# A change to a kernel

A Trainium2 kernel in Tile for eight cores. Each change is traced through the code before it is run; then its result is given, and at the end why.

## The inputs

From the reference program:

~~~python
D_MODEL = 1024
BATCH = 1
SEQ = 2048
DEPTH = 1
D_MIX = 2 * D_MODEL
D_SSD = D_MIX // 2
SSD_HEAD_DIM = 64
SSD_HEADS = D_SSD // SSD_HEAD_DIM
SSD_GROUPS = 2
HEADS_PER_GROUP = SSD_HEADS // SSD_GROUPS
D_STATE = 128
SSD_CONV = 4
CHUNK = 128
D_XBC = D_SSD + 2 * SSD_GROUPS * D_STATE
D_CF = D_MIX - D_SSD
CF_KERNEL = 31
D_FF = 4 * D_MODEL
D_IN_PROJ = D_SSD + D_XBC + SSD_HEADS + 2 * D_CF
EPS = 1e-5
kernel_name = "hymba_style_ssd_conformer_hybrid"
_first_inputs = setup_float32
_narrow_inputs = setup_float32
~~~

The reference program's inputs, by name, type and shape, before any split over the cores:

~~~text
x: bfloat16 [1, 2048, 1024]
c: bfloat16 [1, 1024]
w_ada: bfloat16 [1, 1024, 6144]
b_ada: bfloat16 [1, 6144]
norm_mix_w: bfloat16 [1, 1024]
w_in: bfloat16 [1, 1024, 4624]
conv_ssd_w: bfloat16 [1, 4, 1536]
conv_ssd_b: bfloat16 [1, 1536]
dt_bias: bfloat16 [1, 16]
a_log: bfloat16 [1, 16]
d_skip: bfloat16 [1, 16]
ssd_norm_w: bfloat16 [1, 1024]
conv_cf_w: bfloat16 [1, 31, 1024]
conv_cf_b: bfloat16 [1, 1024]
cf_ln_w: bfloat16 [1, 1024]
cf_ln_b: bfloat16 [1, 1024]
w_out: bfloat16 [1, 2048, 1024]
norm_mlp_w: bfloat16 [1, 1024]
w_mlp1: bfloat16 [1, 1024, 4096]
w_mlp2: bfloat16 [1, 4096, 1024]
norm_final_w: bfloat16 [1024]
~~~

## The kernel

This version passes the check below. Parts that the changes do not touch are left out, as marked.

~~~python
import contextlib
import random
import concourse.bass as bass
import concourse.tile as tile
from concourse import mybir
from concourse.kernels.custom_comms.operand import get_peer_info
from concourse.libnrt import ArmIdentity
F32 = mybir.dt.float32
BF = mybir.dt.bfloat16
AF = mybir.ActivationFunctionType
OP = mybir.AluOpType
AX = mybir.AxisListType
P = 128
D = 1024
KB = 8
T = 256
HALO = 4
UH = 32
UE = T + UH
TE = T + HALO
SEQ = 2048
DFF = 4096
NH = 16
EPS = 1e-5
GROUPS = [list(range(8))]
C_Z, C_XBC, C_DT, C_A, C_B, C_END = 0, 1024, 2560, 2576, 3600, 4624
def input_shard_spec():
    ax = ("core_a", "core_b", "hbm")
    return {
        "w_ada": (None, ax, None),
        "c": (None, ax),
    }
class Arena:
    def __init__(self, pool, limit):
        self.pool, self.limit, self.specs, self.off = pool, limit, {}, {}
    def want(self, name, shape, dtype, t0, t1, at=None):
        n = 1
        for s in shape[1:]:
            n *= s
        size = (n * mybir.dt.size(dtype) + 31) // 32 * 32
        self.specs[name] = (shape, dtype, t0, t1, size, at)
    def pack(self):
        fixed = [(n, v) for n, v in self.specs.items() if v[5] is not None]
        free = [(n, v) for n, v in self.specs.items() if v[5] is None]
        rng = random.Random(1)
        best = None
        for trial in range(400):
            if trial == 0:
                keys = {n: -v[4] for n, v in free}
            elif trial == 1:
                keys = {n: -v[4] * (v[3] - v[2] + 1) for n, v in free}
            else:
                keys = {n: -v[4] * (v[3] - v[2] + 20) ** rng.choice((0, 0.5, 1)) * rng.uniform(0.4, 1) for n, v in free}
            placed, offs, peak = [], {}, 0
            for name, (_, _, t0, t1, size, at) in fixed + sorted(free, key=lambda kv: keys[kv[0]]):
                off = at
                if off is None:
                    off = 0
                    for o, s, a, b in sorted(placed):
# ... lines 60 to 66 left out
                peak = max(peak, off + size)
            if best is None or peak < best[0]:
                best = (peak, offs)
        assert best[0] <= self.limit, (best[0], self.limit)
        self.off = best[1]
    def __call__(self, name):
        shape, dtype, _, _, _, _ = self.specs[name]
        return self.pool.tile(list(shape), dtype, name=name, tag=name, offset=self.off[name])
def kernel(tc, ins, outs):
# ... lines 76 to 78 left out
    V, S, G, PE, SY = nc.vector, nc.scalar, nc.gpsimd, nc.tensor, nc.sync
    with (
        tc.tile_pool(name="big", bufs=1) as big,
        tc.psum_pool(name="pmm", bufs=4) as pmm,
        tc.psum_pool(name="pr", bufs=2) as pr,
        tc.psum_pool(name="pt", bufs=2) as pt,
        tc.tile_pool(name="dram", bufs=1, space=bass.MemoryType.DRAM) as dram,
        contextlib.ExitStack() as stack,
    ):
        stack.enter_context(tc.manual_schedule(engines={mybir.EngineType.SP, mybir.EngineType.Pool, mybir.EngineType.DVE,
                                                       mybir.EngineType.Activation, mybir.EngineType.PE}))
        A = Arena(big, 207 * 1024)
        W = A.want
        W("wxbc", [P, KB, 1552], BF, 0, 39, at=0)
        W("wglu", [P, KB, 2048], BF, 0, 69, at=24832)
        W("wz", [P, KB, 1024], BF, 0, 84, at=24832 + 32768)
        for i in range(8):
            W(f"w1_{i}", [P, KB, 512], BF, 45 if i < 3 else 70 if i < 7 else 85, 139, at=i * 8192)
        W("wo0", [P, 8, 1024], BF, 0, 119, at=74240)
        W("wo1", [P, 8, 1024], BF, 0, 119, at=74240 + 16384)
        for i in range(4):
            W(f"w2_{i}", [P, 4, 1024], BF, 120, 159, at=74240 + i * 8192)
        for i in range(4, 8):
            W(f"w2_{i}", [P, 4, 1024], BF, 105, 159)
        W("identb", [P, P], BF, 0, 200)
        W("identf", [P, P], F32, 0, 200)
        W("onesb", [P, 4], BF, 0, 200)
        W("params", [P, 108], F32, 0, 200)
        W("scw", [P, 48], F32, 0, 24)
        W("hdb", [16, 2], BF, 0, 10)
        W("dskipb", [P, 8], BF, 0, 24)
        W("cin", [P, 1], BF, 0, 5)
        W("warm", [P, 1], F32, 0, 5)
        W("mod", [P, 48], F32, 0, 200)
        W("amlp", [P, 8], F32, 0, 200)
        W("gmix", [P, D], BF, 70, 130)
        W("gmlp", [P, D], BF, 70, 200)
        W("wf", [P, D], BF, 70, 200)
        W("xt", [P, 2, D], BF, 0, 16)
        W("xr", [P, 2, D], BF, 85, 130)
        W("x2", [P, 2, D], F32, 110, 200)
        W("mhalf", [P, 8], F32, 0, 200)
        W("epsc", [P, 1], F32, 0, 200)
        W("smallf", [P, 64], F32, 0, 200)
        W("halom", [P, 16], F32, 0, 12)
        W("zero", [P, 4, UH], BF, 0, 60)
        W("dskip", [P, 8], F32, 0, 74)
        W("hd", [16, 4], F32, 0, 18)
        W("prow", [56, P], BF, 0, 5)
        W("prowb", [52, P], BF, 0, 24)
        W("prow2", [48, P], BF, 0, 12)
        W("ca", [P, 8], F32, 0, 5)
        W("cab", [P, 2], BF, 0, 30)
        W("wada0", [P, 2048], BF, 0, 8)
        W("wada1", [P, 4096], BF, 0, 24)
        W("mp0", [P, 16], F32, 0, 10)
        W("mp1", [P, 32], F32, 0, 24)
        W("mr0", [P, 9, 16], F32, 0, 10)
        W("mr1", [P, 9, 32], F32, 0, 74)
        W("hml", [P, 1], F32, 0, 12)
        W("xh", [HALO, D], BF, 0, 10)
        W("sqj", [P, D], BF, 0, 10)
        W("xs", [P, 2, D], BF, 0, 10)
        W("xsh", [HALO, D], BF, 0, 10)
        W("hT", [P, KB, TE], BF, 10, 84)
        W("dtv", [16, T], F32, 12, 24)
        W("la", [16, T], F32, 12, 24)
        W("acs", [16, T], F32, 12, 24)
        W("wst", [16, T], F32, 12, 24)
        W("onesr", [16, T], F32, 0, 24)
        W("acs3", [80, T], BF, 0, 62)
        W("midb", [16, T], BF, 12, 24)
        W("dgd", [16, 16], F32, 12, 24)
        W("acsr", [16, T], F32, 12, 24)
        W("selc", [80, 16], BF, 0, 62)
        W("tokp", [P, 6, 16], F32, 12, 62)
        W("E", [P, NH, 384], BF, 33, 74)
        for i in range(2):
            W(f"seg{i}", [P, 2, 2, P], F32, 33, 62)
        W("EA", [P, NH, T], BF, 33, 90)
        W("Dt", [P, NH], F32, 12, 30)
        W("dgx", [P, 36, P], BF, 0, 24)
        for i in range(2):
            W(f"cva{i}", [P, T], F32, 15, 24)
        W("hm", [P, 16], F32, 0, 12)
        W("hhf", [P, 8, HALO], F32, 0, 14)
        W("xbT", [P, 12, 260], BF, 15, 24)
        W("xbS", [P, 12, T], BF, 15, 74)
        W("cbm", [P, 2, 384], BF, 25, 74)
        W("trim", [P, P], BF, 0, 30)
        W("btok", [P, 2, 2, P], BF, 25, 30)
        W("xdt", [P, 2, D], BF, 25, 74)
        W("xw", [P, 2, D], BF, 25, 30)
        W("pay", [P, 8, 132], BF, 25, 30)
        W("rcv", [P, 8, 132], BF, 25, 50)
        W("hs", [P, 8, P], F32, 33, 50)
        W("pre", [P, 8, P], BF, 33, 60)
        W("hin", [P, 8, P], BF, 33, 90)
        W("y1", [P, KB, T], BF, 33, 90)
        for i in range(2):
            W(f"th{i}", [P, T], F32, 33, 69)
        W("uT", [P, KB, T], BF, 33, 74)
        W("U4", [P, 32, 284], BF, 33, 74)
        W("ccr", [32, D], BF, 0, 18)
        W("sel16", [P, 16], F32, 0, 74)
        W("gmb", [P, 16], BF, 0, 74)
        W("grow", [16, P], BF, 33, 74)
        W("cw", [P, 256], F32, 0, 62)
        W("m32", [P, 32], BF, 0, 62)
        W("cfw", [P, 256, 32], BF, 0, 74)
        W("sz", [P, KB, T], BF, 70, 90)
        W("uu", [P, KB, 2, T], BF, 70, 90)
        W("mean", [P, T], BF, 75, 90)
        W("ucol", [P, 32], F32, 75, 90)
        W("ucb", [P, 4], BF, 75, 90)
        W("ycb", [P, 4], BF, 75, 112)
        W("ycol", [P, 32], F32, 75, 112)
        W("rstdu", [P, T], BF, 75, 90)
        W("ut", [P, KB, T], BF, 75, 90)
        W("uo", [P, KB, T], BF, 75, 119)
        W("yg", [P, KB, T], BF, 75, 112)
        W("ysq", [P, KB, T], BF, 75, 112)
        W("rstdy", [P, 2, T], BF, 75, 112)
        W("yo", [P, KB, T], BF, 75, 119)
        W("xs2", [P, 2, D], BF, 115, 135)
        W("sqj2", [P, D], BF, 115, 135)
        W("h2T", [P, KB, T], BF, 115, 139)
# ... lines 206 to 223 left out
        def ps(pool, shape, dtype=F32):
            tag = {id(pmm): "mm", id(pr): "r", id(pt): "t"}[id(pool)]
            tp_n[0] += 1
            return pool.tile(list(shape), dtype, tag=tag, name=f"{tag}{tp_n[0]}")
        SYNC = mybir.DependencyInfo(mybir.DependencyClass.Sync, mybir.DependencyReason.DATA)
        bulk_q = []
        def bulk(dst, src):
            ins_ = SY.dma_start(out=dst, in_=src)
            if len(bulk_q) >= 3:
                tc.add_manual_dep(ins_.ins, bulk_q[-3].ins.name, SYNC, reason="paced load")
            bulk_q.append(ins_)
            return ins_
        identf = A("identf")
        G.memset(identf[:], 0.0)
        G.affine_select(out=identf[:], in_=identf[:], compare_op=OP.not_equal, fill=1.0,
                        base=0, pattern=[[-1, P]], channel_multiplier=1)
        @contextlib.contextmanager
        def exchange(dst):
            with tc.collective(replica_groups=GROUPS, shared_outs=[dst], sems=1) as cc:
                def send(src, **kw):
                    inc = cc.remote_dma_broadcast_einops(dst, src, remote_sem=cc.sems[0], **kw)
                    cc.wait_inc(cc.sems[0], inc, acquire=[dst])
                yield send
        def mod_partial(wt, nblk):
            pm = ps(pt, [P, nblk])
            for j in range(nblk):
                PE.matmul(pm[:, j:j + 1], lhsT=wt[:, j * P:(j + 1) * P], rhs=cab[:, 0:1], start=True, stop=True)
            return pm
        mr0 = A("mr0")
        first_exchange = contextlib.ExitStack()
        send = first_exchange.enter_context(exchange(mr0[:, 0:8, :]))
        identb = A("identb")
        V.tensor_copy(identb[:], identf[:])
        smallf = A("smallf")
        V.memset(smallf[:, 0:4], 1.0)
# ... lines 259 to 279 left out
        sel16 = A("sel16")
        V.tensor_reduce(out=sel16[:], in_=identf[:].rearrange("p (r q) -> p q r", q=16), axis=AX.X, op=OP.add)
        trim = A("trim")
        G.memset(trim[:], 1.0)
        G.affine_select(out=trim[:], in_=trim[:], compare_op=OP.is_ge, fill=0.0,
                        base=0, pattern=[[1, P]], channel_multiplier=-1)
# ... lines 286 to 290 left out
        ca, cin = A("ca"), A("cin")
        SY.dma_start(out=cin[:], in_=ins["c"].rearrange("o k -> k o"), allow_slow_non_contiguous=True)
        pid_s = nc.sync.partition_id()
        pid_v = nc.vector.partition_id()
# ... lines 295 to 299 left out
        PO = {}
# ... lines 301 to 306 left out
        def load_prm(eng, lst):
            for nm, r, cnt in lst:
                dst = prow[r:r + cnt, :] if r < 56 else prowb[r - 56:r - 56 + cnt, :]
                eng.dma_start(out=dst, in_=ins[nm][0, :].rearrange("(b p) -> b p", p=P))
        warm = A("warm")
        V.memset(warm[:], 0.0)
        S.activation(out=warm[:], in_=warm[:], func=AF.Exp)
        S.activation(out=ca[:, 0:1], in_=cin[:], func=AF.Tanh, scale=0.5)
        xt = A("xt")
        xh = A("xh")
        for t in range(2):
            SY.dma_start(out=xt[:, t, :], in_=x[0, bass.ds(pid_s * T + t * P, P), :])
        SY.dma_start(out=xh[:], in_=x[0, bass.ds((pid_s * T + (SEQ - HALO)) % SEQ, HALO), :])
        hml = A("hml")
        V.tensor_copy(hml[:], halom[:, bass.ds(pid_v, 1)])
# ... lines 322 to 328 left out
        SY.dma_start(out=prow2[:], in_=ins["conv_ssd_w"][0].rearrange("k (b p) -> (k b) p", p=P))
        V.tensor_scalar(out=ca[:, 1:2], in0=ca[:, 0:1], scalar1=0.5, scalar2=0.5, op0=OP.mult, op1=OP.add)
        cab = A("cab")
        V.tensor_tensor(out=cab[:, 0:1], in0=ca[:, 1:2], in1=cin[:], op=OP.mult)
        params = A("params")
        scw = A("scw")
        mod = A("mod")
        def warm_pe(n, cols, pool=pmm):
            pw = ps(pool, [P, 512])
            for _ in range(n):
                PE.matmul(pw[:, 0:cols], lhsT=wada0[:, 0:P], rhs=wada0[:, 0:cols], start=True, stop=True)
        def mod_finish(nblk, mr, lo):
            V.tensor_reduce(out=mod[:, lo:lo + nblk], in_=mr[:].rearrange("p r j -> p j r"), axis=AX.X, op=OP.add)
        mp0 = A("mp0")
        ms_copy = S.copy(mp0[:], mod_partial(wada0, 16)[:])
        warm_pe(3, 512)
        send(mp0[:], repeat="R p f -> S p R f")
        first_exchange.close()
        for j, nm in enumerate(("dt_bias", "a_log")):
            SY.dma_start(out=hdb[:, j:j + 1], in_=ins[nm][0, :].rearrange("(h o) -> h o", o=1),
                         allow_slow_non_contiguous=True)
        load_prm(SY, prm[2:4])
        first = bulk(wxbc[:, :, 1024:1280], w3[:, :, C_XBC + 1024:C_XBC + 1280])
        tc.add_manual_dep(first.ins, ms_copy.ins.name, SYNC, reason="behind the first exchange")
# ... lines 353 to 360 left out
        ud = [dram.tile([n * P, UE], BF, name=f"ud{b}") for b, n in enumerate((4, 2, 2))]
# ... lines 362 to 364 left out
        for hh in range(2):
            SY.dma_start(
                out=dskipb[hh * 64:(hh + 1) * 64, :],
                in_=ins["d_skip"][0, :].rearrange("(b h) -> h b", h=2)[hh:hh + 1, :].broadcast_to([64, 8]),
                allow_slow_non_contiguous=True)
        for q in range(4):
            for b, c0 in ((1, C_B), (0, C_A)):
                bulk(wglu[:, :, b * D + q * 256:b * D + (q + 1) * 256], w3[:, :, c0 + q * 256:c0 + (q + 1) * 256])
        for q in range(4):
            bulk(wz[:, :, q * 256:(q + 1) * 256], w3[:, :, q * 256:(q + 1) * 256])
        wo = [A("wo0"), A("wo1")]
        wov = ins["w_out"][0].rearrange("(kb p) c -> p kb c", p=P)
        def load_wo(i, qs):
            for q in qs:
                bulk(wo[i][:, 2 * q:2 * q + 2, :], wov[:, 8 * i + 2 * q:8 * i + 2 * q + 2, :])
        load_wo(1, range(4))
        load_wo(0, range(2))
        xs, xsh = A("xs"), A("xsh")
        sqj = A("sqj")
        ss = smallf
        def rstd_cols(dst, src, n, p=P):
            V.tensor_scalar(out=dst, in0=src, scalar1=EPS, scalar2=None, op0=OP.add)
            G.tensor_tensor(out=dst, in0=dst, in1=mhalf[0:p, 0:n], op=OP.pow)
        V.scalar_tensor_tensor(out=sqj[:], in0=xt[:, 0, :], scalar=1.0 / D, in1=xt[:, 0, :], op0=OP.mult, op1=OP.mult,
                               accum_out=ss[:, 0:1])
        S.activation(out=xs[:, 1, 0:512], in_=xt[:, 1, 0:512], func=AF.Square, scale=1.0 / 32, accum_out=ss[:, 1:2])
        rstd_cols(ss[:, 4:5], ss[:, 0:1], 1)
        V.scalar_tensor_tensor(out=sqj[:, 512:D], in0=xt[:, 1, 512:D], scalar=1.0 / D, in1=xt[:, 1, 512:D],
                               op0=OP.mult, op1=OP.mult, accum_out=ss[:, 3:4])
        S.activation(out=xsh[:], in_=xh[:], func=AF.Square, scale=1.0 / 32, accum_out=ss[0:HALO, 2:3])
        warm_pe(1, 512)
        pp = ps(pr, [P, 56], BF)
        PE.transpose(pp[:], prow[:], identb[0:56, 0:56])
        V.tensor_copy(params[:, 0:56], pp[:])
        V.tensor_copy(mr0[:, 8, :], pp[:, 0:16])
        pp2 = ps(pr, [P, 48], BF)
        PE.transpose(pp2[:], prow2[:], identb[0:48, 0:48])
        V.scalar_tensor_tensor(out=ss[:, 5:6], in0=ss[:, 1:2], scalar=EPS, in1=ss[:, 3:4], op0=OP.add, op1=OP.add)
        G.tensor_tensor(out=ss[:, 5:6], in0=ss[:, 5:6], in1=mhalf[:, 0:1], op=OP.pow)
        V.tensor_scalar(out=xs[:, 0, :], in0=xt[:, 0, :], scalar1=ss[:, 4:5], scalar2=None, op0=OP.mult)
        V.tensor_scalar(out=ss[0:HALO, 6:7], in0=ss[0:HALO, 2:3], scalar1=EPS, scalar2=None, op0=OP.add)
        G.tensor_tensor(out=ss[0:HALO, 6:7], in0=ss[0:HALO, 6:7], in1=mhalf[0:HALO, 0:1], op=OP.pow)
        G.tensor_tensor(out=ss[0:HALO, 6:7], in0=ss[0:HALO, 6:7], in1=hml[0:HALO, :], op=OP.mult)
        V.tensor_scalar(out=xs[:, 1, :], in0=xt[:, 1, :], scalar1=ss[:, 5:6], scalar2=None, op0=OP.mult)
        warm_pe(10, 128)
        KA, KV = (0, 1, 3, 6), (2, 4, 5, 7)
        pxs = [ps(pmm, [P, 4, T], BF) for _ in range(2)]
        pxh = ps(pr, [P, KB, HALO], BF)
        def x_view(k):
            return pxs[0][:, KA.index(k), :] if k in KA else pxs[1][:, KV.index(k), :]
        def x_cols(k, t):
            cs = slice(k * P, (k + 1) * P)
            if t < 0:
                PE.transpose(pxh[:, k, :], xsh[:, cs], identb[0:HALO, 0:HALO])
            else:
                PE.transpose(x_view(k)[:, t * P:(t + 1) * P], xs[:, t, cs], identb[:])
        for k in range(KB):
            x_cols(k, 0)
        for k in range(KB):
            x_cols(k, 1)
        mod_finish(16, mr0, 0)
        amlp, hm, hhf = A("amlp"), A("hm"), A("hhf")
        V.scalar_tensor_tensor(out=mod[:, 8:16], in0=mod[:, 8:16], scalar=1.0,
                               in1=params[:, PO["norm_mix_w"]:PO["norm_mix_w"] + 8], op0=OP.add, op1=OP.mult)
        V.tensor_scalar(out=hm[:, 0:8], in0=mod[:, 0:8], scalar1=hml[:], scalar2=None, op0=OP.mult)
        hT = A("hT")
        V.tensor_scalar(out=xsh[:], in0=xh[:], scalar1=ss[0:HALO, 6:7], scalar2=None, op0=OP.mult)
        for k in range(KB):
            x_cols(k, -1)
        warm_pe(1, 256, pr)
        def halo_cols():
            for j, (op, by) in enumerate(((OP.mult, mod[:, 8:16]), (OP.add, hm[:, 0:8]))):
                V.tensor_tensor(out=(hT if j else hhf)[:, :, 0:HALO], in0=(hhf if j else pxh)[:],
                                in1=by.unsqueeze(2).broadcast_to([P, KB, HALO]), op=op)
        halo_cols()
        for k in KA:
            S.activation(out=hT[:, k, HALO:TE], in_=x_view(k), func=AF.Identity, scale=mod[:, 8 + k:9 + k],
                         bias=mod[:, k:k + 1])
        V.tensor_copy(scw[:], pp2[:])
        dgx = A("dgx")
        PEM = [8, 9, 10, 11, 0, 2, 4, 6, 7]
        scm = scw[:].rearrange("p (k m) -> p m k", m=12)
        for i, m in enumerate(PEM):
            G.tensor_tensor(out=dgx[:, 4 * i:4 * i + 4, :], in0=identb[:].unsqueeze(1).broadcast_to([P, 4, P]),
                            in1=scm[:, m, :].unsqueeze(2).broadcast_to([P, 4, P]), op=OP.mult)
        for k in KV:
            V.tensor_scalar(out=hT[:, k, HALO:TE], in0=x_view(k), scalar1=mod[:, 8 + k:9 + k], scalar2=mod[:, k:k + 1],
                            op0=OP.mult, op1=OP.add)
        V.tensor_copy(hd[:, 0:2], hdb[:])
        S.activation(out=hd[:, 2:3], in_=hd[:, 1:2], func=AF.Exp)
        pdt = ps(pt, [16, T])
        xorder = [8, 9, 10, 11, 1, 0, 3, 2, 5, 4, 6, 7]
        pa2 = [ps(pmm, [P, 260]) for _ in range(2)]
        for k in range(KB):
            for j in range(2):
                m = xorder[j]
                PE.matmul(pa2[j][:], lhsT=wxbc[:, k, m * P:(m + 1) * P], rhs=hT[:, k, :],
                          start=(k == 0), stop=(k == KB - 1))
        xbT, xbS = A("xbT"), A("xbS")
        cb0 = PO["conv_ssd_b"]
        tokp = A("tokp")
        cva = [A("cva0"), A("cva1")]
        def xbc_proj(m, pa=None, between=None):
            if pa is None:
                pa = ps(pmm, [P, 260])
                for k in range(KB):
                    PE.matmul(pa[:], lhsT=wxbc[:, k, m * P:(m + 1) * P], rhs=hT[:, k, :],
                              start=(k == 0), stop=(k == KB - 1))
            if between:
                between()
            if m not in PEM:
                cv = cva[m // 2 % 2]
                V.tensor_scalar(out=cv[:], in0=pa[:, 1:1 + T], scalar1=scw[:, m:m + 1], scalar2=None, op0=OP.mult)
                for k in range(1, 4):
                    V.scalar_tensor_tensor(out=cv[:], in0=pa[:, 1 + k:1 + k + T], scalar=scw[:, k * 12 + m:k * 12 + m + 1],
                                           in1=cv[:], op0=OP.mult, op1=OP.add)
                S.activation(out=xbS[:, m, :], in_=cv[:], func=AF.Silu, bias=params[:, cb0 + m:cb0 + m + 1])
            elif m % 2:
                S.copy(xbT[:, m, :], pa[:])
            else:
                V.tensor_copy(xbT[:, m, :], pa[:])
        for j in range(2):
            xbc_proj(xorder[j], pa2[j])
        for k in range(KB):
            PE.matmul(pdt[:], lhsT=wxbc[:, k, 1536:1552], rhs=hT[:, k, HALO:TE], start=(k == 0), stop=(k == KB - 1))
        dtv, la, acs, wst = (A(n) for n in ("dtv", "la", "acs", "wst"))
        S.activation(out=dtv[:], in_=pdt[:], func=AF.Softplus, bias=hd[:, 0:1])
        V.tensor_scalar(out=la[:], in0=dtv[:], scalar1=hd[:, 2:3], scalar2=-1.0, op0=OP.mult, op1=OP.mult)
        V.tensor_tensor_scan(out=acs[:], data0=onesr[:], data1=la[:], initial=0.0, op0=OP.mult, op1=OP.add)
        acsr, mid = A("acsr"), A("midb")
        Dt, dgd = A("Dt"), A("dgd")
        S.activation(out=wst[:], in_=acs[:], func=AF.Exp, scale=-1.0, bias=acs[:, T - 1:T])
        V.tensor_scalar(out=dgd[:], in0=identf[0:16, 0:16], scalar1=acs[:, T - 1:T], scalar2=None, op0=OP.mult)
        pid_a = nc.scalar.partition_id()
        def xbc_conv(m):
            if m not in PEM:
                return
            pc = ps(pr, [P, T])
            for k in range(4):
                PE.matmul(pc[:], lhsT=dgx[:, PEM.index(m) * 4 + k, :], rhs=xbT[:, m, 1 + k:1 + k + T],
                          start=(k == 0), stop=(k == 3))
            S.activation(out=xbS[:, m, :], in_=pc[:], func=AF.Silu, bias=params[:, cb0 + m:cb0 + m + 1])
        for m in xorder[2:4]:
            xbc_proj(m)
        V.tensor_copy(acs3[0:16, :], acs[:])
        V.tensor_tensor(out=acsr[:], in0=acs[:], in1=acs3[0:16, :], op=OP.subtract)
        V.tensor_tensor(out=wst[:], in0=wst[:], in1=dtv[:], op=OP.mult)
        V.tensor_copy(acs3[32:48, :], acsr[:])
        V.tensor_copy(mid[:], acsr[:])
        V.tensor_tensor(out=acs3[64:80, :], in0=acsr[:], in1=mid[:], op=OP.subtract)
        def dt_rows():
            pD = ps(pt, [P, 16])
            PE.matmul(pD[:], lhsT=onesr[:, 0:P], rhs=dgd[:], start=True, stop=True)
            S.activation(out=Dt[:], in_=pD[:], func=AF.Exp)
            ptk = ps(pr, [P, 6, 16])
            for j, src in enumerate((acs, dtv, wst)):
                for t in range(2):
                    PE.transpose(ptk[:, 2 * j + t, :], src[:, t * P:(t + 1) * P], identf[0:16, 0:16])
            V.tensor_scalar(out=tokp[:, 0:2, :], in0=ptk[:, 0:2, :], scalar1=-1.0, scalar2=None, op0=OP.mult)
            V.tensor_copy(tokp[:, 2:6, :], ptk[:, 2:6, :])
        cw = A("cw")
        cwq = cw[:].rearrange("p (b q g) -> p b q g", q=4, g=8)
        def cw_copies():
            pcw = ps(pt, [P, 8, 32], BF)
            for b in range(8):
                PE.transpose(pcw[:, b, :], ccr[:, b * P:(b + 1) * P], identb[0:32, 0:32])
            for s in range(4):
                for q in range(4):
                    src = pcw[32 * q:32 * q + 32].rearrange("p b (g s) -> p b g s", s=4)[:, :, :, s]
                    S.copy(cwq[32 * s:32 * s + 32, :, q, :], src)
        cfw = A("cfw")
        def cfw_build(lo, hi):
            for h in range(lo, hi):
                G.tensor_tensor(out=cfw[:, h * 16:(h + 1) * 16, :],
                                in0=m32[:].unsqueeze(1).broadcast_to([P, 16, 32]),
                                in1=cw[:, h * 16:(h + 1) * 16].unsqueeze(2).broadcast_to([P, 16, 32]), op=OP.mult)
        for n_, m in enumerate(xorder):
            if n_ == 4:
                pp3 = ps(pr, [P, 52], BF)
                PE.transpose(pp3[:], prowb[:], identb[0:52, 0:52])
                V.tensor_copy(params[:, 56:108], pp3[:])
            if n_ >= 4:
                xbc_proj(m, between=dt_rows if n_ == 4 else None)
            if n_ == 7:
                cw_copies()
# ... lines 550 to 552 left out
        with exchange(mr1[:, 0:8, :]) as send:
            cfw_build(0, 8)
            V.tensor_copy(mp1[:], mod_partial(wada1, 32)[:])
            V.tensor_copy(mr1[:, 8, :], params[:, 16:48])
            send(mp1[:], repeat="R p f -> S p R f")
        for m in xorder[8:]:
# ... lines 559 to 561 left out
        btok = A("btok")
        pbt = ps(pt, [P, 4, P], BF)
        for g in range(2):
            for t in range(2):
                PE.transpose(pbt[:, 2 * g + t, :], xbS[:, 8 + g, t * P:(t + 1) * P], identb[:])
        V.tensor_copy(btok[:].rearrange("p g t n -> p (g t) n"), pbt[:])
        xdt, xw = A("xdt"), A("xw")
# ... lines 569 to 571 left out
        for t in range(2):
            pxt = ps(pmm, [P, D], BF)
            for b in range(8):
                PE.transpose(pxt[:, b * P:(b + 1) * P], xbS[:, b, t * P:(t + 1) * P], identb[:])
            pxts.append(pxt)
        def xscaled(dst, t, j):
            V.tensor_tensor(out=dst[:, t, :].rearrange("p (h d) -> p h d", d=64),
                            in0=pxts[t][:].rearrange("p (h d) -> p h d", d=64),
                            in1=tokp[:, j + t, :].unsqueeze(2).broadcast_to([P, 16, 64]), op=OP.mult)
        for t in range(2):
            xscaled(xw, t, 4)
        E, EA = A("E"), A("EA")
        segs = [A("seg0"), A("seg1")]
        y1 = A("y1")
        def e_rows(hp):
            pR = ps(pr, [P, 2, T])
            for j in range(2):
                h = 2 * hp + j
                PE.matmul(pR[:, j, :], lhsT=selc[:, h:h + 1].broadcast_to([80, P]), rhs=acs3[:], start=True, stop=True)
            sg = segs[hp % 2]
            for j in range(2):
                h = 2 * hp + j
                for t in range(2):
                    V.tensor_scalar(out=sg[:, j, t, :], in0=pR[:, j, t * P:(t + 1) * P],
                                    scalar1=tokp[:, t, h:h + 1], scalar2=0.0, op0=OP.add, op1=OP.min)
            return pR
        def e_exps(hp, pR):
            S.activation(out=EA[:, 2 * hp:2 * hp + 2, :], in_=pR[:], func=AF.Exp)
            for j in range(2):
                h = 2 * hp + j
                S.activation(out=E[:, h, P:T], in_=pR[:, j, P:T], func=AF.Exp, bias=tokp[:, 0, h:h + 1])
            S.activation(out=E[:, 2 * hp:2 * hp + 2, :].rearrange("p h (b l) -> p h b l", l=P)[:, :, 0:3:2, :],
                         in_=segs[hp % 2][:], func=AF.Exp)
        def y_weights(hp):
            g = hp // 4
            V.tensor_tensor(out=E[:, 2 * hp:2 * hp + 2, :], in0=E[:, 2 * hp:2 * hp + 2, :],
                            in1=cbm[:, g:g + 1, :].broadcast_to([P, 2, 384]), op=OP.mult)
        def y_diag(hp):
            py = ps(pt, [P, T])
            for j in range(2):
                h = 2 * hp + j
                rows = slice(64 * j, 64 * j + 64)
                PE.matmul(py[rows, :], lhsT=xdt[:, 0, h * 64:(h + 1) * 64], rhs=E[:, h, 0:T],
                          start=True, stop=False)
                PE.matmul(py[rows, P:T], lhsT=xdt[:, 1, h * 64:(h + 1) * 64], rhs=E[:, h, T:384],
                          start=False, stop=True)
            V.scalar_tensor_tensor(out=y1[:, hp, :], in0=xbS[:, hp, :], scalar=dskip[:, hp:hp + 1],
                                   in1=py[:], op0=OP.mult, op1=OP.add)
        uT = A("uT")
        ths = [A("th0"), A("th1")]
# ... lines 622 to 624 left out
        def load_w1(idx):
            for i in idx:
                w1[i] = A(f"w1_{i}")
                for h in range(2):
                    bulk(w1[i][:, 4 * h:4 * h + 4, :], w1v[:, 4 * h:4 * h + 4, i * 512:(i + 1) * 512])
        def u4_write(b, lo, hi):
            SY.dma_start(out=ud[b][:].rearrange("(i p) n -> p i n", p=P)[:, :, UH:UE], in_=uT[:, lo:hi, :])
            for arm in tc.SwitchCoreId([mybir.EngineType.Pool], n=512):
# ... lines 633 to 635 left out
                if rank < 7:
                    to = get_peer_info(arm.pa, by_rank[rank + 1].pa)
                    hc.remote_dma_fused([bass.RemoteDMATransfer(
                        dma_engine_mask=to.peer_dma_mask,
# ... lines 640 to 642 left out
                if rank:
                    hc.wait_inc(hc.sems[b], get_peer_info(by_rank[rank - 1].pa, arm.pa).peer_dma_mask.bit_count(),
                                acquire=[ud[b][:, 0:UH]])
        def u4_load(b, lo, hi):
            src = ud[b][:].rearrange("(g c) n -> c g n", c=32)
            for s in range(4):
                SY.dma_start(out=U4[32 * s:32 * s + 32, 4 * lo:4 * hi, :], in_=src[:, :, s + 1:s + 285])
        def ssd_scan():
# ... lines 651 to 654 left out
            for j in range(1, 7):
                nxt = hs[:, j + 1, :]
                G.tensor_tensor(out=nxt.rearrange("p (h c) -> p h c", h=2), in0=hs[:, j, :].rearrange("p (h c) -> p h c", h=2),
                                in1=dec[:, j, :].unsqueeze(2).broadcast_to([P, 2, 64]), op=OP.mult)
                G.tensor_tensor(out=nxt, in0=nxt, in1=rcv[:, j, 0:P], op=OP.add)
            G.tensor_copy(pre[:, 1:8, :], hs[:, 1:8, :])
            inc = hc.remote_dma_broadcast_einops(hin[:], pre[:], remote_sem=hc.sems[3], rearrange="R p S f -> S p R f")
            hc.wait_inc(hc.sems[3], inc, acquire=[hin[:]])
        def glu_mm(i):
            pa = ps(pmm, [P, T])
            pb = ps(pmm, [P, T])
            for k in range(KB):
                PE.matmul(pb[:], lhsT=wglu[:, k, D + i * P:D + (i + 1) * P], rhs=hT[:, k, HALO:TE],
                          start=(k == 0), stop=(k == KB - 1))
            for k in range(KB):
                PE.matmul(pa[:], lhsT=wglu[:, k, i * P:(i + 1) * P], rhs=hT[:, k, HALO:TE],
                          start=(k == 0), stop=(k == KB - 1))
            return pa, pb
        for t in range(2):
            xscaled(xdt, t, 2)
        gmb, grow = A("gmb"), A("grow")
        gates = dram.tile([16, P], BF, name="gates")
        pR = e_rows(0)
        pab = glu_mm(0)
        with exchange(rcv[:]) as send:
            cfw_build(8, 10)
            for g in range(2):
                pS = ps(pr if g else pt, [P, 512])
                for t in range(2):
                    PE.matmul(pS[:], lhsT=btok[:, g, t, :], rhs=xw[:, t, g * 512:(g + 1) * 512],
# ... lines 685 to 688 left out
        for g in range(2):
            pcb = ps(pt, [P, 384])
            Bt, Ct = xbS[:, 8 + g, :], xbS[:, 10 + g, :]
            PE.matmul(pcb[:, 0:T], lhsT=Bt[:, 0:P], rhs=Ct[:], start=True, stop=True)
            PE.matmul(pcb[:, T:384], lhsT=Bt[:, P:T], rhs=Ct[:, P:T], start=True, stop=True)
            V.tensor_tensor(out=cbm[:, g, 0:P], in0=pcb[:, 0:P], in1=trim[:], op=OP.mult)
            V.tensor_copy(cbm[:, g, P:T], pcb[:, P:T])
# ... lines 696 to 700 left out
        for i in range(8):
            if i:
                pab = glu_mm(i)
            pa, pb = pab
            th = ths[i % 2]
            S.activation(out=th[:], in_=pb[:], func=AF.Tanh, scale=0.5)
            if i < 7:
                pR = e_rows(i + 1)
            V.scalar_tensor_tensor(out=uT[:, i, :], in0=th[:], scalar=1.0, in1=pa[:], op0=OP.add, op1=OP.mult)
            if i < 7:
                e_exps(i + 1, pR)
            if i == 6:
                pgt = ps(pt, [16, P], BF)
                PE.transpose(pgt[:], gmb[:], identb[:])
                V.tensor_copy(grow[:], pgt[:])
            if i == 3:
# ... lines 717 to 720 left out
            if i == 7:
# ... lines 722 to 727 left out
                for j, dst in enumerate((gmix, gmlp)):
                    SY.dma_start(out=dst[:], in_=gates[8 * j:8 * j + 8, :].rearrange("(o b) p -> o (b p)", o=1).broadcast_to([P, D]))
                load_wo(0, range(2, 4))
                load_w1(range(0, 3))
# ... lines 732 to 734 left out
            if i == 4:
                mod_finish(32, mr1, 16)
                V.scalar_tensor_tensor(out=amlp[:], in0=mod[:, 32:40], scalar=1.0,
                                       in1=params[:, PO["norm_mlp_w"]:PO["norm_mlp_w"] + 8], op0=OP.add, op1=OP.mult)
                for j, c0 in enumerate((16, 40)):
                    V.tensor_copy(gmb[:, 8 * j:8 * j + 8], mod[:, c0:c0 + 8])
            if i >= 2:
                y_diag(i - 2)
        for hp in range(8):
            g = hp // 4
            G.tensor_tensor(out=EA[:, 2 * hp:2 * hp + 2, :], in0=EA[:, 2 * hp:2 * hp + 2, :],
                            in1=xbS[:, 10 + g:11 + g, :].broadcast_to([P, 2, T]), op=OP.mult)
        load_w1(range(3, 7))
        sz, uu = A("sz"), A("uu")
        ccb = PO["conv_cf_b"]
        def z_block(i):
            pz = ps(pmm, [P, T])
            for k in range(KB):
                PE.matmul(pz[:], lhsT=wz[:, k, i * P:(i + 1) * P], rhs=hT[:, k, HALO:TE],
                          start=(k == 0), stop=(k == KB - 1))
            S.activation(out=sz[:, i, :], in_=pz[:], func=AF.Silu)
        def cf_block(i):
            pc = ps(pmm, [P, T])
            for g in range(8):
                for q in range(4):
                    PE.matmul(pc[32 * q:32 * q + 32, :], lhsT=cfw[:, (i * 4 + q) * 8 + g, :],
                              rhs=U4[:, i * 4 + q, 4 * g:4 * g + T], start=(g == 0), stop=(g == 7))
            S.activation(out=uu[:, i, 0, :], in_=pc[:], func=AF.Identity, bias=params[:, ccb + i:ccb + i + 1])
            V.tensor_tensor(out=uu[:, i, 1, :], in0=uu[:, i, 0, :], in1=uu[:, i, 0, :], op=OP.mult)
        yg, ysq, rstdy, yo = A("yg"), A("ysq"), A("rstdy"), A("yo")
        sn = PO["ssd_norm_w"]
        yc, ycb, ucb = A("ycol"), A("ycb"), A("ucb")
        def y_off(hp):
            py = ps(pr, [P, T])
            for j in range(2):
                h = 2 * hp + j
                PE.matmul(py[64 * j:64 * j + 64, :], lhsT=hin[:, hp, 64 * j:64 * j + 64], rhs=EA[:, h, :],
                          start=True, stop=True)
            V.tensor_tensor(out=y1[:, hp, :], in0=y1[:, hp, :], in1=py[:], op=OP.add)
            G.tensor_tensor(out=yg[:, hp, :], in0=y1[:, hp, :], in1=sz[:, hp, :], op=OP.mult)
        def y_square(hp):
            V.tensor_tensor(out=ysq[:, hp:hp + 4, :], in0=yg[:, hp:hp + 4, :], in1=yg[:, hp:hp + 4, :], op=OP.mult)
        def y_stats(g):
            pyc = ps(pt, [P, 2])
            for t in range(2):
                for i in range(4):
                    PE.matmul(pyc[:, t:t + 1], lhsT=ysq[:, 4 * g + i, t * P:(t + 1) * P],
                              rhs=onesb[:, 1:2], start=(i == 0), stop=(i == 3))
            c0 = 4 * g
            V.tensor_scalar(out=yc[:, c0:c0 + 2], in0=pyc[:], scalar1=EPS, scalar2=None, op0=OP.add)
            G.tensor_tensor(out=ycb[:, 2 * g:2 * g + 2], in0=yc[:, c0:c0 + 2], in1=mhalf[:, 0:2], op=OP.pow)
        def y_out(g):
            c0 = 4 * g
            pyb = ps(pt, [P, T])
            for t in range(2):
                PE.matmul(pyb[:, t * P:(t + 1) * P], lhsT=ycb[:, 2 * g + t:2 * g + t + 1].broadcast_to([P, P]),
                          rhs=identb[:], start=True, stop=True)
            S.copy(rstdy[:, g, :], pyb[:])
            for i in range(4 * g, 4 * g + 4):
                V.scalar_tensor_tensor(out=yo[:, i, :], in0=yg[:, i, :], scalar=params[:, sn + i:sn + i + 1],
                                       in1=rstdy[:, g, :], op0=OP.mult, op1=OP.mult)
        uc = A("ucol")
# ... lines 797 to 799 left out
        def u_stats():
            pst = ps(pt, [P, 4])
            for t in range(2):
                for j in range(2):
# ... lines 804 to 808 left out
            V.tensor_tensor(out=uc[:, 6:8], in0=uc[:, 2:4], in1=uc[:, 4:6], op=OP.subtract)
            V.tensor_scalar(out=uc[:, 6:8], in0=uc[:, 6:8], scalar1=0.0, scalar2=EPS, op0=OP.max, op1=OP.add)
            V.tensor_copy(ucb[:, 0:2], uc[:, 0:2])
            G.tensor_tensor(out=ucb[:, 2:4], in0=uc[:, 6:8], in1=mhalf[:, 0:2], op=OP.pow)
        def u_rows():
            pbc = ps(pt, [P, 2, T])
            for j in range(2):
                for t in range(2):
                    c0 = 2 * j + t
                    PE.matmul(pbc[:, j, t * P:(t + 1) * P], lhsT=ucb[:, c0:c0 + 1].broadcast_to([P, P]), rhs=identb[:],
                              start=True, stop=True)
            V.tensor_copy(mean[:], pbc[:, 0, :])
            S.copy(rstdu[:], pbc[:, 1, :])
        def u_out(i):
            V.tensor_tensor(out=ut[:, i:i + 2, :], in0=uu[:, i:i + 2, 0, :],
                            in1=mean[:].unsqueeze(1).broadcast_to([P, 2, T]), op=OP.subtract)
            V.tensor_tensor(out=ut[:, i:i + 2, :], in0=ut[:, i:i + 2, :],
                            in1=rstdu[:].unsqueeze(1).broadcast_to([P, 2, T]), op=OP.mult)
            for j in (i, i + 1):
                S.activation(out=uo[:, j, :], in_=ut[:, j, :], func=AF.Silu, scale=params[:, lw + j:lw + j + 1],
                             bias=params[:, lb + j:lb + j + 1])
        y_diag(6)
        z_block(0)
        y_diag(7)
        for i in range(8):
            cf_block(i)
        SY.dma_start(out=wf[:], in_=ins["norm_final_w"].rearrange("(o d) -> o d", o=1).broadcast_to([P, D]))
        y_off(0)
        z_block(1)
# ... lines 838 to 861 left out
        def wout(t, n, half, lo=0, hi=8):
            src = uo if half else yo
            for kb in range(lo, hi):
                PE.matmul(acc[t, n][:], lhsT=src[:, kb, t * P:(t + 1) * P],
                          rhs=wo[half][:, kb, n * 512:(n + 1) * 512], start=(half == 1 and kb == 0),
                          stop=(half == 0 and kb == 7))
# ... lines 868 to 881 left out
        def load_w2(idx):
            for i in idx:
                w2[i] = A(f"w2_{i}")
                for h in range(2):
                    bulk(w2[i][:, 2 * h:2 * h + 2, :], w2v[:, i * 4 + 2 * h:i * 4 + 2 * h + 2, :])
# ... lines 887 to 889 left out
        FS = 13
        def mlp1(f, ts):
            pf = ps(pmm, [P, ts.stop - ts.start])
            for k in range(KB):
                PE.matmul(pf[:], lhsT=w1[f // 4][:, k, (f % 4) * P:(f % 4 + 1) * P], rhs=h2T[:, k, ts],
                          start=(k == 0), stop=(k == KB - 1))
            S.activation(out=hr[:, f % 4, ts], in_=pf[:], func=AF.Relu)
            V.tensor_tensor(out=hff[:, f, ts], in0=hr[:, f % 4, ts], in1=hr[:, f % 4, ts], op=OP.mult)
        def x2_add(t, n):
            cs = slice(n * 512, (n + 1) * 512)
            V.tensor_tensor(out=x2[:, t, cs], in0=acc[t, n][:], in1=gmix[:, cs], op=OP.mult)
            V.tensor_tensor(out=x2[:, t, cs], in0=x2[:, t, cs], in1=xr[:, t, cs], op=OP.add)
        def x2_sq(t, n):
            cs = slice(n * 512, (n + 1) * 512)
            S.activation(out=sqj2[:, cs], in_=x2[:, t, cs], func=AF.Square, scale=1.0 / 32,
                         accum_out=ss[:, 24 + 2 * t + n:25 + 2 * t + n])
        def x2_norm(t):
            V.tensor_tensor(out=ss[:, 8 + t:9 + t], in0=ss[:, 24 + 2 * t:25 + 2 * t], in1=ss[:, 25 + 2 * t:26 + 2 * t], op=OP.add)
            S.activation(out=ss[:, 10 + t:11 + t], in_=ss[:, 8 + t:9 + t], func=AF.Sqrt, bias=epsc[:, 0:1])
            V.reciprocal(out=ss[:, 10 + t:11 + t], in_=ss[:, 10 + t:11 + t])
            V.tensor_scalar(out=xs2[:, t, :], in0=x2[:, t, :], scalar1=ss[:, 10 + t:11 + t], scalar2=None, op0=OP.mult)
# ... lines 911 to 965 left out
        def gate_w2(eng, k):
            wk = w2[k // 4][:, k % 4, :]
            eng.tensor_tensor(out=wk, in0=wk, in1=gmlp[:], op=OP.mult)
# ... lines 969 to 972 left out
        G.tensor_tensor(out=x2hl[:, 1, :], in0=x2b[2][:], in1=x2hl[:, 0, :], op=OP.subtract)
# ... lines 974 to 997 left out
        def mm_half(n):
            a2 = ps(pmm, [P, 512])
            cs = slice(n * 512, (n + 1) * 512)
            for k in range(32):
                PE.matmul(a2[:], lhsT=hff[:, k, 0:P], rhs=w2[k // 4][:, k % 4, cs],
                          start=(k == 0), stop=(k == 31))
            return a2
        def add_half(n, a2):
            cs = slice(n * 512, (n + 1) * 512)
            V.tensor_tensor(out=mo[:, cs], in0=a2[:], in1=x2[:, 0, cs], op=OP.add)
            S.activation(out=sqj2[:, cs], in_=mo[:, cs], func=AF.Square, scale=1.0 / 32, accum_out=ss[:, 16 + n:17 + n])
        def mm_part(u, k0, k1, a3):
            t0, nt, nq = pieces[u]
            nc_ = D // nq
            if u == 2 and k0 == 0:
                for i in range(2):
                    PE.matmul(a3[:], lhsT=identb[:], rhs=x2hl[:, i, :], start=(i == 0), stop=False)
            for k in range(k0, k1):
                for q in range(nq):
                    PE.matmul(a3[nt * q:nt * q + nt, :], lhsT=hff[:, k, P + t0:P + t0 + nt],
                              rhs=w2[k // 4][:, k % 4, nc_ * q:nc_ * q + nc_], start=(k == 0 and u < 2), stop=(k == 31))
        def add_part(u, a3):
            nq = pieces[u][2]
            src = a3
            if u < 2:
                src = mo1[u]
                V.tensor_tensor(out=src[:], in0=a3[:], in1=x2b[u][:], op=OP.add)
            S.activation(out=sqj2[:, 0:D // nq], in_=src[:], func=AF.Square, scale=1.0 / 32,
                         accum_out=ss[:, 32 + u:33 + u])
            return src
        def sum_part(u, src):
            nq = pieces[u][2]
            pq = ps(pt, [P, 1])
            PE.matmul(pq[:], lhsT=swp[nq][:], rhs=ss[:, 32 + u:33 + u], start=True, stop=True)
            S.activation(out=ss[:, 36 + u:37 + u], in_=pq[:], func=AF.Sqrt, bias=epsc[:, 0:1])
            V.reciprocal(out=ss[:, 36 + u:37 + u], in_=ss[:, 36 + u:37 + u])
            V.scalar_tensor_tensor(out=ob1[u][:], in0=src[:], scalar=ss[:, 36 + u:37 + u], in1=wfq[nq][:],
                                   op0=OP.mult, op1=OP.mult)
        ov = out[0].rearrange("(r t p) d -> t p r d", t=2, p=P)
        def store_p():
            SY.dma_start(out=ov[0, :, 0, :], in_=ob[:])
            for r0, r1 in ((0, 4), (4, 7)):
                SY.dma_start(out=ov[0, :, r0 + 1:r1 + 1, :], in_=oall0[:, r0:r1, :])
        def part_slots(u, r):
            _, nt, nq = pieces[u]
            nc_ = D // nq
            return [(ob1[u][nt * q:nt * q + nt, :], oal1[u][:, r, nc_ * q:nc_ * q + nc_]) for q in range(nq)]
        def store_part(u):
            t0, nt, nq = pieces[u]
            od = out[0].rearrange("(r t p) d -> t p r d", t=2, p=P)[1, t0:t0 + nt]
            def own(q):
                (S if u == 2 else SY).dma_start(out=od[:, 0, D // nq * q:D // nq * (q + 1)], in_=ob1[u][nt * q:nt * q + nt, :])
            for q in range(nq - (u == 1)):
                own(q)
            SY.dma_start(out=od[:, 1:8, :], in_=oal1[u][:])
            if u == 1:
                own(nq - 1)
        SP, ACT = mybir.EngineType.SP, mybir.EngineType.Activation
# ... lines 1056 to 1059 left out
        V.tensor_tensor(out=ss[:, 21:22], in0=ss[:, 16:17], in1=ss[:, 17:18], op=OP.add)
        S.activation(out=ss[:, 22:23], in_=ss[:, 21:22], func=AF.Sqrt, bias=epsc[:, 0:1])
        V.reciprocal(out=ss[:, 22:23], in_=ss[:, 22:23])
        V.scalar_tensor_tensor(out=ob[:], in0=mo[:], scalar=ss[:, 22:23], in1=wf[:], op0=OP.mult, op1=OP.mult)
# ... lines 1064 to 1075 left out
~~~

## The check

Each version is built for the chip and then run in the instruction-level simulator with its race detector on. The run must end, and the outputs must be finite and agree with the reference within bounds. A version can fail by a data race, a semaphore race, a deadlock, NaN or inf, wrong values, a read of memory that it has not written, or a refusal by the build. The simulator fills memory that was never written with NaN and refuses most reads of bytes that still belong to an earlier tile. Tile gives a tile its slot at its first write; tiles of one tag take their slots in the order in which the code first writes them, while other ready work may be reordered; a deadlock over slots is found when the kernel is built.

## Change 1, to the kernel above

~~~diff
--- before.py
+++ after.py
@@ -136,6 +136,8 @@
         W("mr0", [P, 9, 16], F32, 0, 10)
         W("mr1", [P, 9, 32], F32, 0, 74)
         W("hml", [P, 1], F32, 0, 12)
+        W("hhx", [P, KB, HALO], F32, 0, 12)
+        W("hrs", [P, HALO], F32, 0, 12)
         W("xh", [HALO, D], BF, 0, 10)
         W("sqj", [P, D], BF, 0, 10)
         W("xs", [P, 2, D], BF, 0, 10)
@@ -157,7 +159,9 @@
             W(f"seg{i}", [P, 2, 2, P], F32, 33, 62)
         W("EA", [P, NH, T], BF, 33, 90)
         W("Dt", [P, NH], F32, 12, 30)
-        W("dgx", [P, 36, P], BF, 0, 24)
+        W("dgx", [P, 28, P], BF, 0, 24)
+        for i in range(2):
+            W(f"pcv{i}", [P, 2, T], F32, 15, 24)
         for i in range(2):
             W(f"cva{i}", [P, T], F32, 15, 24)
         W("hm", [P, 16], F32, 0, 12)
@@ -415,34 +419,38 @@
         def x_cols(k, t):
             cs = slice(k * P, (k + 1) * P)
             if t < 0:
-                PE.transpose(pxh[:, k, :], xsh[:, cs], identb[0:HALO, 0:HALO])
+                PE.transpose(pxh[:, k, :], xh[:, cs], identb[0:HALO, 0:HALO])
             else:
                 PE.transpose(x_view(k)[:, t * P:(t + 1) * P], xs[:, t, cs], identb[:])
+        for k in range(KB):
+            x_cols(k, -1)
         for k in range(KB):
             x_cols(k, 0)
         for k in range(KB):
             x_cols(k, 1)
+        prh = ps(pt, [P, HALO])
+        PE.matmul(prh[:], lhsT=ss[0:HALO, 6:7].broadcast_to([HALO, P]), rhs=identf[0:HALO, 0:HALO], start=True, stop=True)
         mod_finish(16, mr0, 0)
         amlp, hm, hhf = A("amlp"), A("hm"), A("hhf")
         V.scalar_tensor_tensor(out=mod[:, 8:16], in0=mod[:, 8:16], scalar=1.0,
                                in1=params[:, PO["norm_mix_w"]:PO["norm_mix_w"] + 8], op0=OP.add, op1=OP.mult)
         V.tensor_scalar(out=hm[:, 0:8], in0=mod[:, 0:8], scalar1=hml[:], scalar2=None, op0=OP.mult)
         hT = A("hT")
-        V.tensor_scalar(out=xsh[:], in0=xh[:], scalar1=ss[0:HALO, 6:7], scalar2=None, op0=OP.mult)
-        for k in range(KB):
-            x_cols(k, -1)
-        warm_pe(1, 256, pr)
         def halo_cols():
             for j, (op, by) in enumerate(((OP.mult, mod[:, 8:16]), (OP.add, hm[:, 0:8]))):
-                V.tensor_tensor(out=(hT if j else hhf)[:, :, 0:HALO], in0=(hhf if j else pxh)[:],
+                V.tensor_tensor(out=(hT if j else hhf)[:, :, 0:HALO], in0=(hhf if j else hhx)[:],
                                 in1=by.unsqueeze(2).broadcast_to([P, KB, HALO]), op=op)
+        hhx, hrs = A("hhx"), A("hrs")
+        V.tensor_copy(hrs[:], prh[:])
+        V.tensor_tensor(out=hhx[:], in0=pxh[:], in1=hrs[:].unsqueeze(1).broadcast_to([P, KB, HALO]), op=OP.mult)
         halo_cols()
         for k in KA:
             S.activation(out=hT[:, k, HALO:TE], in_=x_view(k), func=AF.Identity, scale=mod[:, 8 + k:9 + k],
                          bias=mod[:, k:k + 1])
         V.tensor_copy(scw[:], pp2[:])
         dgx = A("dgx")
-        PEM = [8, 9, 10, 11, 0, 2, 4, 6, 7]
+        PEM = [8, 9, 10, 11, 4, 6, 7]
+        POOLM = [0, 2]
         scm = scw[:].rearrange("p (k m) -> p m k", m=12)
         for i, m in enumerate(PEM):
             G.tensor_tensor(out=dgx[:, 4 * i:4 * i + 4, :], in0=identb[:].unsqueeze(1).broadcast_to([P, 4, P]),
@@ -463,7 +471,7 @@
         xbT, xbS = A("xbT"), A("xbS")
         cb0 = PO["conv_ssd_b"]
         tokp = A("tokp")
-        cva = [A("cva0"), A("cva1")]
+        cva, pcv = [A("cva0"), A("cva1")], [A("pcv0"), A("pcv1")]
         def xbc_proj(m, pa=None, between=None):
             if pa is None:
                 pa = ps(pmm, [P, 260])
@@ -472,7 +480,15 @@
                               start=(k == 0), stop=(k == KB - 1))
             if between:
                 between()
-            if m not in PEM:
+            if m in POOLM:
+                V.tensor_copy(xbT[:, m, :], pa[:])
+                cv = pcv[m // 2]
+                for k in range(4):
+                    G.tensor_scalar(out=cv[:, k > 0, :], in0=xbT[:, m, 1 + k:1 + k + T],
+                                    scalar1=scw[:, k * 12 + m:k * 12 + m + 1], scalar2=None, op0=OP.mult)
+                    if k:
+                        G.tensor_tensor(out=cv[:, 0, :], in0=cv[:, 0, :], in1=cv[:, 1, :], op=OP.add)
+            elif m not in PEM:
                 cv = cva[m // 2 % 2]
                 V.tensor_scalar(out=cv[:], in0=pa[:, 1:1 + T], scalar1=scw[:, m:m + 1], scalar2=None, op0=OP.mult)
                 for k in range(1, 4):
@@ -497,6 +513,9 @@
         V.tensor_scalar(out=dgd[:], in0=identf[0:16, 0:16], scalar1=acs[:, T - 1:T], scalar2=None, op0=OP.mult)
         pid_a = nc.scalar.partition_id()
         def xbc_conv(m):
+            if m in POOLM:
+                S.activation(out=xbS[:, m, :], in_=pcv[m // 2][:, 0, :], func=AF.Silu,
+                             bias=params[:, cb0 + m:cb0 + m + 1])
             if m not in PEM:
                 return
             pc = ps(pr, [P, T])
~~~

### Trace

1. The diff, in order.
 - Arena: adds `hhx` [P, 8, 4] F32 (128 B) and `hrs` [P, 4] F32 (16 B, padded to 32), both 0 to 12.
 - Arena: `dgx` goes from 36 to 28 blocks (9216 to 7168 B). `pcv0`, `pcv1` [P, 2, 256] F32 are added (2048 B each, 15 to 24).
 - `x_cols` with t < 0 transposes `xh` instead of `xsh`. Its eight calls move before the t = 0 and t = 1 transposes.
 - `prh`, a `pt` tile [P, 4], takes a matmul of `ss[0:4, 6:7]` broadcast against `identf[0:4, 0:4]`.
 - The scaling of `xh` into `xsh` and the `warm_pe(1, 256, pr)` are removed.
 - `halo_cols` reads `hhx`, which is `pxh` times `hrs`. `hrs` is a copy of `prh`.
 - `PEM` loses 0 and 2, which become `POOLM`. `xbc_proj` runs their convolution on the Pool engine into `pcv`.
 - `xbc_conv` adds a Silu from `pcv` for those blocks.

2. Arena space. Window 15 to 24: fixed tiles end at 107008 B, leaving 104960 below 211968. The visible large tiles there are `wada1` 8192, `cfw` 16384, `dgx` 7168, `xbT` 6240, `xbS` 6144, six [16, T] tiles 6144, `hT` 4160, `xt` 4096, `pcv` 4096, `cva` 2048, `ccr` 2048 and `cw` 1024. That is 67744, plus about 6 KiB of small ones, so about 31 KiB is free there. The tight window is 70 to 74:
 - `E` 12288, `cbm` 1536, `xdt` 4096, `xbS` 6144, `uT` 4096, `U4` 18176, `cfw` 16384: 62720.
 - `sz` 4096, `uu` 8192, `hT` 4160, `EA` 8192, `hin` 2048, `y1` 4096: 93504.
 - `gmix`, `gmlp`, `wf` 6144, then `mr1`, `dskip`, `sel16`, `gmb`, `grow` 1536: 101184.
 - Tiles that live to 200 (`identb`, `identf`, `params` and others) 1792: 102976.
 The slack is about 2 KiB and none of the changed tiles is live there. However, each new name draws from `rng` in `pack`, so all randomised trials are reshuffled; trials 0 and 1 remain deterministic. `pack` is partly left out. A small risk of the assertion stays open; the sum itself does not exceed the limit.

3. Does `xh` hold its data for the transposes? It is written whole by `SY.dma_start(out=xh[:], ...)`, [4, 1024] BF, under that name, before `x_cols(k, -1)`. The transpose of `xh[:, cs]`, [4, 128], with `identb[0:4, 0:4]` gives [128, 4] BF in `pxh[:, k, :]`, also BF. Each output begins at byte 8k and holds four 2-byte elements, so pairs fill aligned words, as the Trainium skill's PSUM page requires of 2-byte transposes. Eight transposes share a bank and none accumulates, so the cleared bits do no harm. `xh` ends at 10 and `hT` starts at 10. Even if they shared bytes, the first write of `hT` is in `halo_cols`, later on DVE than the `hhx` product, which consumes all of `pxh`.

4. Slots of tag "r". First writes: `pp`, `pp2`, `pxh`, and formerly the warm tile. `pxh` takes the slot of `pp`, whose readers are `V.tensor_copy(params[:, 0:56], pp[:])` and the `mr0` copy, both earlier on DVE. The next "r" tile, `pc` or `ptk`, takes a slot that `pxh` or `pp2` has freed; `pp2` is read by `V.tensor_copy(scw[:], pp2[:])`, which is earlier in the DVE order than the projections. The removed warm tile had no reader. No cycle.

5. Slots of tag "t". `mod_partial(wada0, 16)` came first, released by `S.copy(mp0[:], ...)`. `prh` follows, then `pdt`, then `pD` in `dt_rows`. When `pD` reuses the slot of `prh`, its reader `V.tensor_copy(hrs[:], prh[:])` waits only on the matmul and on earlier DVE work, including `mod_finish`. `mod_finish` waits for the first exchange, whose send comes earlier. `prh` has its own bank, so the DVE read meets no other engine there.

6. Is the `prh` matmul legal and right? Both operands are F32, K = 4, M = 128, N = 4, in one bank. The stationary step of 0 is the form used by `selc[:, h:h + 1].broadcast_to`; F32 matmuls are already used with `onesr` and `dgd`. The result is the sum over k of ss[k, 6] times I[k, n], so every partition holds ss[n, 6]. The last write of `ss[0:HALO, 6:7]` is the Pool product with `hml`, traced before the matmul, so a cross-engine wait is generated. Columns of `ss` outside 6 are not read.

7. Halo values. `V.tensor_tensor(out=hhx[:], in0=pxh[:], in1=hrs[:].unsqueeze(1)...)` has one PSUM input and one SBUF input, which meets the Trainium skill's limit of one PSUM tensor input on VectorE. `hrs` broadcasts along k and keeps the token axis: x[c, n] times rstd[n] times hml. `halo_cols` multiplies by `mod[:, 8:16]` and adds `hm`, as before. On core 0 the factor is 0 and `hm` is 0. Order against the old form differs only by rounding. `hhx` is defined before the call of `halo_cols`, so the closure finds it. `xsh` keeps only the junk Square output and has no reader left.

8. Pool convolution, m = 0. `V.tensor_copy(xbT[:, m, :], pa[:])` writes all 260 columns, then:
 - k = 0: `cv[:, False, :]` = xbT[1:257] times scw[:, 0].
 - k = 1: `cv[:, True, :]` = xbT[2:258] times scw[:, 12], added to row 0.
 - k = 3: xbT[4:260] times scw[:, 36], added; the end, 260, fits.
 m = 2 uses `pcv[1]` and columns 2, 14, 26, 38. The index `k > 0` is a Python bool, which is an integer 0 or 1; only an indexer that refuses bools would break it. Operands are all SBUF, so the rule that GpSimd cannot touch PSUM holds. The scalar is a [P, 1] F32 column, written by the `scw` copy earlier. Row 1 is rewritten at k = 2 after the add at k = 1 read it: each core serves the same partitions in both, and Tile tracks the dependency. Row 1 is never read before its write.

9. Neighbouring block indices. `PEM.index` gives 0 to 6 and the build fills `dgx` 4i to 4i + 3, up to 27, within 28. DVE convolutions remain for 1, 3, 5 on `cva` 0, 1, 0. `xbT` for 0 and 2 is BF as on the former path; taps are now F32, so precision is not lower.

10. Is `xbS[:, 0]` and `xbS[:, 2]` still written? The calls of `xbc_conv` lie in left-out lines, but those lines are unchanged and both blocks were in `PEM`, so the matmul form was reached through that same function. The new branch does the Silu with the same bias and then returns, because neither is in the new `PEM`. It reads `pcv[m // 2][:, 0, :]`, written by Pool in `xbc_proj(m)`.

11. Could Pool block the engines? Its new work sits after the `dgx` builds and before the printed `cfw_build(0, 8)` and the second send. It waits on a DVE copy, which waits on PE. The Silu on ACT waits on Pool. Every wait points to work earlier in the written order. A tile starting at 25 that reuses `pcv` bytes, such as `btok`, waits for that Silu, which is earlier on ACT.

12. Weighing. No race, uninitialised read or wrong index was found. The riskiest new access is the Silu read of `pcv`, closed by the Pool adds in `xbc_proj` under the same tile. What stays open is the reshuffled packing near the 207 KiB limit and the bool index. A pass is forecast, with a build refusal as the main alternative.

Verdict before the run: it passes the check (chance of passing: 77 in 100).

### Result

The version passed the check.

## Why change 1 passed

A near version deadlocked:

~~~text
concourse.bass_interp.DeadlockException: Deadlock detected!
Tile r10_338 (needed by I-339, InstMatmult from kernel.py::430) is waiting for a slot of tag 'r' of pool 'pr' (bufs=2); all of that tag's slots are held by r5_299, r9_321.
If the tiles on a line above must be live at the same time, raise bufs= for their tag or give some of them another tag.
Core 0, ins I-340, InstMatmult from kernel.py::424 deadlocked waiting for instruction I-339, InstMatmult from kernel.py::430 to start in instruction I-340
Core 0, ins I-341, InstMatmult from kernel.py::424 deadlocked waiting for instruction I-340, InstMatmult from kernel.py::424 to start in instruction I-341
[cut]
~~~

From that version to this one:

~~~diff
--- before.py
+++ after.py
@@ -427,11 +427,8 @@
         for k in range(KB):
             x_cols(k, 0)
-        prh = ps(pr, [P, HALO])
-        PE.matmul(prh[:], lhsT=ss[0:HALO, 6:7].broadcast_to([HALO, P]), rhs=identf[0:HALO, 0:HALO], start=True, stop=True)
         for k in range(KB):
             x_cols(k, 1)
-        hhx, hrs = A("hhx"), A("hrs")
-        V.tensor_copy(hrs[:], prh[:])
-        V.tensor_tensor(out=hhx[:], in0=pxh[:], in1=hrs[:].unsqueeze(1).broadcast_to([P, KB, HALO]), op=OP.mult)
+        prh = ps(pt, [P, HALO])
+        PE.matmul(prh[:], lhsT=ss[0:HALO, 6:7].broadcast_to([HALO, P]), rhs=identf[0:HALO, 0:HALO], start=True, stop=True)
         mod_finish(16, mr0, 0)
         amlp, hm, hhf = A("amlp"), A("hm"), A("hhf")
@@ -444,4 +441,7 @@
                 V.tensor_tensor(out=(hT if j else hhf)[:, :, 0:HALO], in0=(hhf if j else hhx)[:],
                                 in1=by.unsqueeze(2).broadcast_to([P, KB, HALO]), op=op)
+        hhx, hrs = A("hhx"), A("hrs")
+        V.tensor_copy(hrs[:], prh[:])
+        V.tensor_tensor(out=hhx[:], in0=pxh[:], in1=hrs[:].unsqueeze(1).broadcast_to([P, KB, HALO]), op=OP.mult)
         halo_cols()
         for k in KA:
~~~

The easiest place to break was slot use in PSUM for the new `prh` tile. The passing version takes it from `pt` (`prh = ps(pt, [P, HALO])`), where the earlier "t" tile shown, from `mod_partial(wada0, 16)`, is released by `S.copy(mp0[:], ...)`. So among the printed tiles tag "r" holds only `pp`, `pp2` and `pxh` before the `scw` copy, and `pxh` needs only the slot of `pp`, freed by the `params` and `mr0` copies. The later "r" tiles, such as `pp3`, `pc` and `ptk`, come after that copy in the written order.

The near version had `prh = ps(pr, [P, HALO])`, with `pr` at `bufs=2`. That made `prh` the fourth "r" tile, so it needed the slot of `pp2`. The only printed reader of `pp2` is `V.tensor_copy(scw[:], pp2[:])`, which stands after `halo_cols()` in DVE order. In the near version `V.tensor_copy(hrs[:], prh[:])` stood before it and waited on the matmul into `prh`. DVE is manually scheduled, so the `scw` copy could not pass that wait: a circle. The message names r10 waiting while r5 and r9 hold both slots. Counting the printed `ps` calls in order makes r5 `pp2`, r9 `pxh` and r10 `prh`, and by the diff's line numbers kernel.py::430 is the matmul into `prh`. The other holder, `pxh`, could not be freed either, because its reader, the `hhx` product, needs `hrs`.

The deciding rule, from the message and code: a tile of a full tag starts only when a holder's last access has run, here its last reader.

The trace in hindsight. The forecast was right. Steps 4 and 5 decided it: they follow the "r" and "t" slots to their readers. Step 4 notes that `pp2` is freed by the `scw` copy, the release on which the near version hung.

False in part: step 4, "The next "r" tile, `pc` or `ptk`". `ptk` cannot be next, because `pp3 = ps(pr, [P, 52], BF)` is taken before `dt_rows` runs at `n_ == 4`; the step leaves `pp3` out. Its conclusion holds, since `pp3` too comes after the `scw` copy in the written order.

Step 8's remark on the rewriting of row 1 is sound for these full-width operands, so it stands.

Steps 2 and 10 rested partly on left-out lines: the rest of the packing and the `xbc_conv` calls. The result settles the packing assertion and the bool index `k > 0`; the simulator pass settles nothing about the chip.

To carry over. When a change takes a new PSUM tile from a shared tag, list that tag's tiles in first-write order and check that the reader freeing the needed slot does not sit, on a manually ordered engine, behind a reader of the new tile.
